# A change to a kernel

A Trainium2 kernel in Tile. Each change is traced through the code before it is run; then its result is given, and at the end why.

## The inputs

From the reference program:

~~~python
D_MODEL = 1024
BATCH = 1
SEQ = 1024
DEPTH = 2
CTX_LEN = 256
GRID_W = 64
HEAD_DIM = 64
D_MIX = D_MODEL
D_LRU = D_MIX // 2
LRU_BLOCKS = D_LRU // HEAD_DIM
LRU_BLOCK = D_LRU // LRU_BLOCKS
LRU_CONV_W = 4
LRU_PAD = (2, 1)
LRU_C = 8.0
GA_HEADS = D_MIX // 4 // HEAD_DIM
GA_KV = GA_HEADS // 2
WA_HEADS = D_MIX // 4 // HEAD_DIM
WA_KV = WA_HEADS // 2
WINDOW = 128
Q_BLOCK = 128
D_FF = 2816
FFN_CONV_W = 3
FFN_PAD = (1, 1)
ROPE_BASE = 10000.0
EPS = 1e-6
NEG_INF = -1e30
ATTN_SCALE = HEAD_DIM ** -0.5
IN_SPLITS = (D_LRU, D_LRU, GA_HEADS * HEAD_DIM, GA_KV * HEAD_DIM, GA_KV * HEAD_DIM,
             WA_HEADS * HEAD_DIM, WA_KV * HEAD_DIM, WA_KV * HEAD_DIM)
D_IN = sum(IN_SPLITS)
kernel_name = "hymba_style_rglru_gqa_swa_convffn_dit"
_drawn_inputs = setup_inputs
def setup_inputs(seed: int = 0) -> dict:
    key = jax.random.key(seed)
    ks = jax.random.split(key, 26)
    f32 = jnp.float32
    def nrm(k, shape, s):
        return jax.random.normal(k, shape, f32) * s
    u = jax.random.uniform(ks[12], (DEPTH, 2, D_LRU), f32, 0.9, 0.999)
    a0 = u ** (1.0 / LRU_C)
    lam = jnp.log(a0) - jnp.log1p(-a0)
    return {
        "x": nrm(ks[0], (BATCH, SEQ, D_MODEL), 1.0),
        "c": nrm(ks[1], (BATCH, D_MODEL), 1.0),
        "ctx": nrm(ks[2], (BATCH, CTX_LEN, D_MODEL), 1.0),
        "c_ctx": nrm(ks[3], (D_MODEL,), 1.0),
        "w_mod": nrm(ks[4], (DEPTH, D_MODEL, 6 * D_MODEL), 0.5 * D_MODEL ** -0.5),
        "b_mod": nrm(ks[5], (DEPTH, 6 * D_MODEL), 0.02),
        "norm1_g": 1.0 + nrm(ks[6], (DEPTH, D_MODEL), 0.05),
        "w_in": nrm(ks[7], (DEPTH, D_MODEL, D_IN), D_MODEL ** -0.5),
        "lru_conv_w": nrm(ks[8], (DEPTH, LRU_CONV_W, D_LRU), LRU_CONV_W ** -0.5),
        "lru_conv_b": nrm(ks[9], (DEPTH, D_LRU), 0.01),
        "lru_w_a": nrm(ks[10], (DEPTH, 2, LRU_BLOCKS, LRU_BLOCK, LRU_BLOCK), LRU_BLOCK ** -0.5),
        "lru_b_a": nrm(ks[11], (DEPTH, 2, D_LRU), 0.01),
        "lru_w_x": nrm(ks[13], (DEPTH, 2, LRU_BLOCKS, LRU_BLOCK, LRU_BLOCK), LRU_BLOCK ** -0.5),
        "lru_b_x": nrm(ks[14], (DEPTH, 2, D_LRU), 0.01),
        "lru_lam": lam,
        "ga_q_norm_g": 1.0 + nrm(ks[15], (DEPTH, HEAD_DIM), 0.05),
        "ga_k_norm_g": 1.0 + nrm(ks[16], (DEPTH, HEAD_DIM), 0.05),
        "wa_sink": nrm(ks[17], (DEPTH, WA_HEADS), 0.5),
        "w_out": nrm(ks[18], (DEPTH, D_MIX, D_MODEL), D_MIX ** -0.5),
        "norm2_g": 1.0 + nrm(ks[19], (DEPTH, D_MODEL), 0.05),
        "w_up": nrm(ks[20], (DEPTH, D_MODEL, 2 * D_FF), D_MODEL ** -0.5),
        "ffn_conv_w": nrm(ks[21], (DEPTH, FFN_CONV_W, 2 * D_FF), FFN_CONV_W ** -0.5),
        "ffn_conv_b": nrm(ks[22], (DEPTH, 2 * D_FF), 0.01),
        "w_down": nrm(ks[23], (DEPTH, D_FF, D_MODEL), D_FF ** -0.5),
        "final_norm_g": 1.0 + nrm(ks[24], (D_MODEL,), 0.05),
    }
def setup_inputs(seed=0):
    import zlib
    import numpy as np
    out = dict(_drawn_inputs(seed))
    spreads = {}
    factors = {'lru_b_a': 45.345,
     'lru_b_x': 24.375,
     'ga_q_norm_g': 8.0,
     'ga_k_norm_g': 8.0,
     'wa_sink': 64.0,
     'norm2_g': 3.007,
     'ffn_conv_b': 8.0}
    for name, (base, spread) in spreads.items():
        noise = np.random.default_rng([zlib.crc32(name.encode()), seed]).standard_normal(out[name].shape)
        drawn = base * np.exp(spread * noise) if base else spread * noise
        out[name] = jnp.asarray(drawn.astype(out[name].dtype))
    for name, factor in factors.items():
        out[name] = (out[name] * factor).astype(out[name].dtype)
    return out
~~~

## The kernel

This version passes the check below. Parts that the changes do not touch are left out, as marked.

~~~python
import math
from contextlib import ExitStack
import numpy as np
import concourse.bass as bass
import concourse.tile as tile
from concourse import mybir
F32 = mybir.dt.float32
F32R = mybir.dt.float32r
BF16 = mybir.dt.bfloat16
AF = mybir.ActivationFunctionType
OP = mybir.AluOpType
AX = mybir.AxisListType
P = 128
D = 1024
KT = D // P
SEQ = 1024
CTX = 256
TOK = SEQ + CTX
DEPTH = 2
HD = 64
DFF = 2816
NH = DFF // P
EPS = 1e-6
CHUNKS = {"c": (0, CTX), "A": (CTX, 512), "B": (CTX + 512, 512), "B0": (CTX + 512, 256), "B1": (CTX + 768, 256)}
PAD = 1288
PC, PL = 2, 260
NROW = 116
O_N1, O_N2, O_CW, O_CB, O_BA, O_BX, O_LAM, O_BM, O_FG = 0, 8, 16, 32, 36, 44, 52, 60, 108
SB0 = 16640
SB_END = 229368
class Region:
    def __init__(self, b, base, size):
        self.b, self.base, self.size, self.at = b, base, size, 0
    def take(self, name, shape, dtype=F32):
        t = self.b.sb(name, shape, dtype, self.base + self.at)
        n = int(np.prod(shape[1:])) * (2 if dtype == BF16 else 4)
        self.at += (n + 31) // 32 * 32
        assert self.at <= self.size, (name, self.at, self.size)
        return t
class Builder:
    def __init__(self, tc, io):
        self.tc, self.nc, self.io = tc, tc.nc, io
        self.n = 0
        self.ps_i = {}
    def sb(self, name, shape, dtype, off):
        self.n += 1
        return self.nc.alloc_sbuf_tensor_at(f"{name}_{self.n}", list(shape), dtype, offset=off).ap()
    def bank(self, ring):
        i = self.ps_i.get(ring, 0)
        self.ps_i[ring] = i + 1
        return self.banks[ring[i % len(ring)]]
    def act(self, out, in_, func=AF.Copy, **kw):
        return self.nc.scalar.activation(out, in_, func, **kw)
    def mm(self, out, lhsT, rhs, start, stop):
        return self.nc.tensor.matmul(out, lhsT, rhs, start=start, stop=stop)
    def tr(self, out, in_, n=P):
        return self.nc.tensor.transpose(out, in_, self.ident[:n, :n])
    def stt(self, out, in0, scalar, in1, op0, op1, eng=None):
        return (eng or self.nc.vector).scalar_tensor_tensor(out, in0, scalar, in1, op0=op0, op1=op1)
    def split(self, hi, lo, src, pool_lo=False):
        self.act(hi, src)
        if pool_lo:
            self.nc.gpsimd.tensor_tensor(lo, src, hi.bitcast(F32), op=OP.subtract)
        else:
            self.nc.vector.tensor_sub(lo, src, hi.bitcast(F32))
    def gemm(self, out, terms):
        n = len(terms) * 3
        i = 0
        for (wh, wl), (xh, xl) in terms:
            for a, b in ((wh, xh), (wh, xl), (wl, xh)):
                self.mm(out, a, b, i == 0, i == n - 1)
                i += 1
    def layout(self):
        at = SB0
        def reg(size):
            nonlocal at
            r = Region(self, at, size)
            at += size
            return r
        self.rc = reg(15840)
        self.A0 = at; at += 40 * 2048
        self.H0 = at; at += 8 * 5120
# ... lines 83 to 89 left out
    def wslot(self, off=None):
        if off is None:
            off = self.W0 + (self.w_i % 6) * 4096
            self.w_i += 1
        return self.sb("w", [P, 1024], F32R, off)
    def rawslot(self):
        t = self.sb("raw", [P, 1024], F32, self.R0 + (self.r_i % 2) * 4096)
        self.r_i += 1
        return t
    def weight(self, src, kk, n, offs=(None, None), pool_lo=True):
        raw = self.rawslot()
        self.nc.sync.dma_start(raw.rearrange("p (k n) -> p k n", k=kk), src)
        hi, lo = self.wslot(offs[0]), self.wslot(offs[1])
        self.split(hi, lo, raw, pool_lo=pool_lo)
        return hi.rearrange("p (k n) -> p k n", k=kk), lo.rearrange("p (k n) -> p k n", k=kk)
    def xtile(self, k, ch):
        if ch == "c":
            t = self.sb("ac", [P, 2, CTX], F32R, self.A0 + (32 + k) * 2048)
            return t[:, 0], t[:, 1]
        i = (0 if ch == "A" else 16) + 2 * k
        return tuple(self.sb("a", [P, 512], F32R, self.A0 + (i + j) * 2048) for j in range(2))
    def xlo(self, k, ch):
        if ch == "c":
            return self.A0 + (32 + k) * 2048 + 1024
        return self.A0 + ((0 if ch == "A" else 16) + 2 * k + 1) * 2048
    def new_x(self, chunks):
        return {ch: [self.xtile(k, ch) for k in range(KT)] for ch in chunks}
    def constants(self):
        nc, io, rc = self.nc, self.io, self.rc
        cst = self.sb("cst", [P, 516 + 128], F32, self.X0)
        nc.sync.dma_start(cst, io["cst"])
        self.ident = rc.take("ident", [P, P])
        nc.vector.tensor_copy(self.ident, cst[:, 0:128])
        self.identb = rc.take("identb", [P, P], BF16)
        nc.vector.tensor_copy(self.identb, cst[:, 0:128])
        self.masks = rc.take("masks", [P, 4, P], BF16)
        nc.vector.tensor_copy(self.masks.rearrange("p a b -> p (a b)"), cst[:, 128:640])
        self.bm = rc.take("bm", [P, 4])
        nc.vector.tensor_copy(self.bm, cst[:, 640:644])
        self.ones = rc.take("ones", [P, 1])
        nc.vector.memset(self.ones, 1.0)
        self.epsc = rc.take("epsc", [P, 1])
        nc.vector.memset(self.epsc, EPS)
        self.rope_at = rc.base + rc.at
        rc.take("rope", [P, 8, 2, HD])
        self.pcol = [rc.take("pcol", [P, NROW]) for _ in range(DEPTH)]
        self.fcol = [rc.take("fcol", [P, 4, 44]) for _ in range(DEPTH)]
        self.mod = [rc.take("mod", [P, 6, 2, KT]) for _ in range(DEPTH)]
        self.gs = [rc.take("gs", [P, 2, 2, KT]) for _ in range(DEPTH)]
        self.cond = rc.take("cond", [P, KT, 32])
        self.lcol = rc.take("lcol", [P, DEPTH, 4, 8])
        self.qkg = [rc.take("qkg", [P, 2, HD]) for _ in range(DEPTH)]
        self.sink = [rc.take("sink", [P, 4]) for _ in range(DEPTH)]
        self.small = [rc.take("small", [P, 60]) for _ in range(4)]
        self.mt = [rc.take("mt", [P, 32]) for _ in range(3)]
    def load_x(self, ch):
        nc, io = self.nc, self.io
        c0, n = CHUNKS[ch]
        src = io["ctx"][0] if ch == "c" else io["x"][0, c0 - CTX:c0 - CTX + n]
        o = self.A0 + {"A": 24, "B": 16, "c": 32}[ch] * 2048
        toks = []
        for b in range(n // P):
            t = self.sb("xt", [P, D], F32, o + b * 4096)
            nc.sync.dma_start(t, src[b * P:(b + 1) * P, :])
            toks.append(t)
        for k in range(KT):
            ps = self.bank((0, 1, 2, 3) if ch == "A" else (4, 5))
            for b, t in enumerate(toks):
                self.tr(ps[:, b * P:(b + 1) * P], t[:, k * P:(k + 1) * P])
            dst = self.h[k][:, c0:c0 + n]
            if k % 2:
                nc.vector.tensor_copy(dst, ps[:, :n])
            else:
                self.act(dst, ps[:, :n])
    def htiles(self):
        return [self.sb("h", [P, TOK], F32, self.H0 + k * 5120) for k in range(KT)]
    def load_rope(self):
        self.rope = self.sb("rope", [P, 8, 2, HD], F32, self.rope_at)
        self.nc.sync.dma_start(self.rope.rearrange("p t a d -> p t (a d)"),
                               self.io["rope"].rearrange("(t p) d -> p t d", p=P))
    def params_early(self):
        nc, io = self.nc, self.io
        craw = self.sb("craw", [16, P], F32, self.X0 + 4096)
        nc.sync.dma_start(craw[0:8], io["c"][0].rearrange("(k p) -> k p", p=P))
        nc.sync.dma_start(craw[8:16], io["c_ctx"].rearrange("(k p) -> k p", p=P))
        ps = self.bank((6,))
        self.tr(ps[:, :16], craw, 16)
        nc.vector.memset(self.cond, 0.0)
        self.act(self.cond[:, :, 0:2], ps[:, :16].rearrange("p (c k) -> p k c", c=2), AF.Silu)
    def params_load(self, l, o):
        nc, io = self.nc, self.io
        ra = self.sb("ra", [NROW, P], F32, o)
        rows = [(io["norm1_g"][l], O_N1, 8), (io["norm2_g"][l], O_N2, 8),
                (io["lru_conv_w"][l].rearrange("a b -> (a b)"), O_CW, 16),
                (io["lru_conv_b"][l], O_CB, 4),
                (io["lru_b_a"][l].rearrange("a b -> (a b)"), O_BA, 8),
                (io["lru_b_x"][l].rearrange("a b -> (a b)"), O_BX, 8),
                (io["lru_lam"][l].rearrange("a b -> (a b)"), O_LAM, 8),
                (io["b_mod"][l], O_BM, 48), (io["final_norm_g"], O_FG, 8)]
        for src, r, n in rows:
            nc.sync.dma_start(ra[r:r + n], src.rearrange("(k p) -> k p", p=P))
            yield
        rb = self.sb("rb", [88, 2, P], F32, o + 512)
        fw = io["ffn_conv_w"][l]
        nc.sync.dma_start(rb[:, 0], fw[0:2].rearrange("a (k p) -> (a k) p", p=P))
        nc.sync.dma_start(rb[0:44, 1], fw[2].rearrange("(k p) -> k p", p=P))
        nc.sync.dma_start(rb[44:88, 1], io["ffn_conv_b"][l].rearrange("(k p) -> k p", p=P))
        yield
        nc.sync.dma_start(self.qkg[l][:, 0], io["ga_q_norm_g"][l].partition_broadcast(P))
        nc.sync.dma_start(self.qkg[l][:, 1], io["ga_k_norm_g"][l].partition_broadcast(P))
        nc.sync.dma_start(self.sink[l], io["wa_sink"][l].partition_broadcast(P))
        yield
        ps = self.bank((4,))
        self.tr(ps[:, :NROW], ra, NROW)
        self.act(self.pcol[l], ps[:, :NROW])
        ps = self.bank((5,))
        for j in range(2):
            self.tr(ps[:, j * 88:(j + 1) * 88], rb[:, j], 88)
        self.act(self.fcol[l].rearrange("p a b -> p (a b)"), ps[:, :176])
        yield
    def lru_cols(self, l):
        nc = self.nc
        pc, lc = self.pcol[l], self.lcol[:, l]
        nc.vector.tensor_scalar(lc[:, 0:2].rearrange("p a b -> p (a b)"), pc[:, O_BA:O_BA + 16], 0.5, None,
                                op0=OP.mult)
        lam = pc[:, O_LAM:O_LAM + 8]
        s = self.small[3]
        e, z, z2, t, r = (s[:, 8 * i:8 * i + 8] for i in range(5))
# ... lines 218 to 220 left out
        self.act(e, e, AF.Exp)
        nc.vector.tensor_scalar(z, e, 2.0, None, op0=OP.add)
        nc.vector.reciprocal(z, z)
        nc.vector.tensor_tensor(z, z, e, op=OP.mult)
        nc.vector.tensor_tensor(z2, z, z, op=OP.mult)
        nc.vector.memset(t, 1.0 / 19.0)
        for n in range(17, 0, -2):
            nc.vector.tensor_tensor(t, t, z2, op=OP.mult)
            nc.vector.tensor_scalar(t, t, 1.0 / n, None, op0=OP.add)
        nc.vector.tensor_tensor(t, t, z, op=OP.mult)
        self.stt(t, t, 2.0, r, OP.mult, OP.add)
        nc.vector.tensor_scalar(lc[:, 2], t, 2.0, None, op0=OP.mult)
        nc.vector.tensor_scalar(lc[:, 3], t, -4.0, None, op0=OP.mult)
    def mod_step(self, l, step, raw=None):
        nc = self.nc
        j, k = divmod(step, KT)
        if raw is None:
            raw = self.rawslot()
        nc.sync.dma_start(raw, self.io["w_mod"][l][k * P:(k + 1) * P, j * D:(j + 1) * D])
        if k == 0:
            self.mod_ps = self.bank((7,))
        for g in range(4):
            self.nc.tensor.matmul(self.mod_ps[32 * g:32 * g + 32, :256], self.cond[:, k],
                                  raw[:, g * 256:(g + 1) * 256], start=(k == 0), stop=(k == KT - 1),
                                  tile_position=(0, 32 * g))
        if k < KT - 1:
            return
        s = self.sb("ms", [P, 256], F32, self.MS0)
        nc.vector.tensor_copy(s, self.mod_ps[:, :256])
        ps = self.bank((6,))
        for f in range(2):
            self.tr(ps[:, f * P:(f + 1) * P], s[:, f * P:(f + 1) * P])
        v = ps[:, :256].rearrange("p (f g c) -> p c g f", f=2, g=4)
        bm = self.pcol[l][:, O_BM + 8 * j:O_BM + 8 * j + 8].rearrange("p (g f) -> p g f", f=2)
        for c in range(2):
            nc.vector.tensor_tensor(self.mod[l][:, j, c].rearrange("p (g f) -> p g f", f=2), v[:, c], bm,
                                    op=OP.add)
        if j in (1, 4):
            w = 0 if j == 1 else 1
            g = self.pcol[l][:, (O_N1, O_N2)[w]:(O_N1, O_N2)[w] + 8]
            for c in range(2):
                self.stt(self.gs[l][:, w, c], self.mod[l][:, j, c], 1.0, g, OP.add, OP.mult)
    def mod_fill(self):
        for s in range(16, 48):
            self.mod_step(0, s, self.sb("mraw", [P, 1024], F32, self.X0 + 35872) if s < 32 else None)
            yield
    def rstd_from(self, out, v, t):
        nc = self.nc
        self.act(out, v, AF.Sqrt)
        nc.vector.reciprocal(out, out)
        nc.vector.tensor_tensor(t, out, out, op=OP.mult)
        nc.vector.tensor_tensor(t, t, v, op=OP.mult)
        nc.vector.tensor_scalar(t, t, -0.5, 1.5, op0=OP.mult, op1=OP.add)
        nc.vector.tensor_tensor(out, out, t, op=OP.mult)
    def stats_add(self, ch, k):
        nc = self.nc
        c0, n = CHUNKS[ch]
        src = self.h[k][:, c0:c0 + n]
        if k < 2:
            acc = self.sb("acc", [P, n], F32, self.T0 + 2048 * k)
            self.act(acc, src, AF.Square)
            self.acc = [acc] if k == 0 else self.acc + [acc]
        else:
            sq = self.sb("sq", [P, n], F32, self.T0 + 2048 * (2 + k % 3))
            self.act(sq, src, AF.Square)
            if k == 3:
                nc.gpsimd.tensor_tensor(self.acc[1], self.acc[1], sq, op=OP.add)
            else:
                nc.vector.tensor_add(self.acc[0], self.acc[0], sq)
            if k == 6:
                nc.vector.tensor_add(self.acc[0], self.acc[0], self.acc[1])
    def stats_fin(self, ch):
        nc = self.nc
        n = CHUNKS[ch][1]
        nb = n // P
        ps = self.bank((6,))
        for b in range(nb):
            self.mm(ps[:, b:b + 1], self.acc[0][:, b * P:(b + 1) * P], self.ones, True, True)
        s = self.small[{"A": 0, "B": 1, "c": 2, "B0": 1, "B1": 2}[ch]]
        v, y, t = s[:, 0:nb], s[:, 8:8 + nb], s[:, 16:16 + nb]
        nc.vector.tensor_scalar(v, ps[:, :nb], 1.0 / D, EPS, op0=OP.mult, op1=OP.add)
        self.rstd_from(y, v, t)
        return y
    def norm_apply(self, l, w, ch, x, y):
        nc = self.nc
        c0, n = CHUNKS[ch]
        c = 1 if ch == "c" else 0
        bc = self.bank((4, 5))
        for b in range(n // P):
            self.tr(bc[:, b * P:(b + 1) * P], y[:, b:b + 1].to_broadcast([P, P]))
        for k in range(KT):
            t = self.sb("nt", [P, n], F32, self.xlo(k, ch))
            sh = self.mod[l][:, 3 * w, c, k:k + 1]
            self.stt(t, self.h[k][:, c0:c0 + n], self.gs[l][:, w, c, k:k + 1], bc[:, :n], OP.mult, OP.mult)
            hi, lo = x[k]
            if k in (2, 5):
                self.act(t, t, AF.Identity, bias=sh)
                self.act(hi, t)
                nc.gpsimd.tensor_tensor(lo, t, hi.bitcast(F32), op=OP.subtract)
                continue
            self.act(hi, t, AF.Identity, bias=sh)
            self.stt(lo, t, sh, hi.bitcast(F32), OP.add, OP.subtract)
    def stats(self, ch):
        for k in range(KT):
            self.stats_add(ch, k)
        return self.stats_fin(ch)
    def norm(self, l, w, ch, x):
        self.norm_apply(l, w, ch, x, self.stats(ch))
    def load_bd(self, l):
        nc = self.nc
        bd = self.sb("bd", [P, 2, 2, 4, P], F32, self.H0 + 6 * 5120)
        nc.gpsimd.memset(bd, 0.0)
        for a, name in ((0, "lru_w_a"), (1, "lru_w_x")):
            for o in range(2):
                for d in range(2):
                    src = self.io[name][l, d].rearrange("(t o) c e -> o c t e", o=2)[o]
                    nc.sync.dma_start(bd[64 * o:64 * o + 64, a, d, :, 64 * o:64 * o + 64], src)
        self.bd = bd
    def proj(self, l, i, ch, x, w, ring):
        n = CHUNKS[ch][1]
        ps = self.bank(ring)
        self.gemm(ps[:, :n], [((w[0][:, k], w[1][:, k]), x[ch][k]) for k in range(KT)])
        return i, ch, ps[:, :n]
    def lru_evac(self, l, i, ch, ps):
        ct, gate = divmod(i, 2)
        c0, n = CHUNKS[ch]
        if not gate:
            r = self.lru_raw(ct)
            p0 = PC if ch == "c" else PL + c0 - CTX
            self.act(r[:, p0:p0 + n], ps)
        else:
            self.act(self.lru_gate(ct)[:, c0:c0 + n], ps, AF.Gelu_apprx_tanh)
    def lslot(self, i, w=TOK):
        return self.sb("lru", [P, w], F32, self.X0 + i * 5120 + (32 if i else 0))
    def lru_raw(self, ct):
        if ct not in self.raws:
            r = self.raws[ct] = self.lslot(0, PAD)
            for a, b in ((0, 2), (258, 260), (1284, 1286)):
                self.nc.gpsimd.memset(r[:, a:b], 0.0)
        return self.raws[ct]
    def lru_gate(self, ct):
        if ct not in self.gates:
            self.gates[ct] = self.lslot(2)
        return self.gates[ct]
    def lru_conv(self, l, ct):
        pc = self.pcol[l]
        r = self.raws[ct]
        u = self.lslot(1)
        cw = lambda i: pc[:, O_CW + 4 * i + ct:O_CW + 4 * i + ct + 1]
        for p0, c0, n in ((PC, 0, CTX), (PL, CTX, SEQ)):
            self.act(u[:, c0:c0 + n], r[:, p0:p0 + n], AF.Identity, bias=pc[:, O_CB + ct:O_CB + ct + 1],
                     scale=cw(2))
            for i, s in ((0, -2), (1, -1), (3, 1)):
                self.stt(u[:, c0:c0 + n], r[:, p0 + s:p0 + s + n], cw(i), u[:, c0:c0 + n], OP.mult, OP.add)
        return u
    def lru(self, l, ct, u):
# ... lines 377 to 379 left out
        for d in range(2):
            j = 4 * d + ct
            A, B, C = (self.lslot(3 + (self.lru_i + q) % 4) for q in range(3))
            self.lru_i += 3
            for dst, a in ((A, 0), (B, 1)):
                for ch in ("c", "A", "B"):
                    c0, n = CHUNKS[ch]
                    ps = self.bank((4, 5))
                    self.mm(ps[:, :n], self.bd[:, a, d, ct], u[:, c0:c0 + n], True, True)
                    self.act(dst[:, c0:c0 + n], ps[:, :n], AF.Tanh, scale=0.5, bias=lc[:, a, j:j + 1])
            self.act(C, A, AF.Tanh, scale=lc[:, 2, j:j + 1], bias=lc[:, 2, j:j + 1])
            self.act(A, A, AF.Exp, scale=lc[:, 3, j:j + 1], bias=lc[:, 3, j:j + 1])
            self.stt(C, A, 1.0, C, OP.add, OP.mult)
            nc.vector.tensor_scalar(A, C, -1.0, 1.0, op0=OP.mult, op1=OP.add)
            self.stt(C, A, 1.0, C, OP.add, OP.mult)
            self.act(C, C, AF.Sqrt, scale=0.25)
            self.stt(B, B, 1.0, u, OP.add, OP.mult)
            nc.vector.tensor_tensor(B, B, C, op=OP.mult)
            scan = nc.vector.tensor_tensor_scan
            if d == 0:
                scan(C, A, B, 0.0, OP.mult, OP.add)
            else:
                scan(C[:, :CTX][:, ::-1], A[:, :CTX][:, ::-1], B[:, :CTX][:, ::-1], 0.0, OP.mult, OP.add)
                scan(C[:, CTX:][:, ::-1], A[:, CTX:][:, ::-1], B[:, CTX:][:, ::-1], C[:, 0:1], OP.mult, OP.add)
            hs.append(C)
        self.hs = hs
    def lru_out(self, l, ct):
        nc = self.nc
        c0 = 0 if l < DEPTH - 1 else CTX
        hs = self.hs
        y = self.sb("ya", [P, TOK], F32, self.H0 + ct * 5120)
        nc.vector.tensor_add(y[:, c0:], hs[0][:, c0:], hs[1][:, c0:])
        nc.vector.tensor_mul(y[:, c0:], y[:, c0:], self.gates[ct][:, c0:])
        self.ya[ct] = y
    def lru_weight(self, l, i, pool_lo=True):
        win = self.io["w_in"][l].rearrange("(k p) n -> p k n", p=P)
        c = (i % 2) * 512 + (i // 2) * P
        return self.weight(win[:, :, c:c + P], 8, P, pool_lo=pool_lo)
    def first_weights(self, l):
        return {i: self.lru_weight(l, i, i > 0) for i in range(3)}
    def in_proj(self, l, x, wc, fillers):
        nc, io = self.nc, self.io
        need = l < DEPTH - 1
        win = io["w_in"][l].rearrange("(k p) n -> p k n", p=P)
        self.raws, self.gates, self.ya, self.lru_i = {}, {}, {}, 0
        def save(ks):
            c0 = 0 if need else CTX
            for k in ks:
                nc.sync.dma_start(self.hsp[k][:, c0:], self.h[k][:, c0:])
        save((6, 7))
        self.load_bd(l)
        wp = {}
        def load(grp):
            ex = {1: (self.X0, self.X0 + 35872), 3: (self.X0 + 10240, self.X0 + 14336)}
            wp[grp] = [self.weight(win[:, 4 * q:4 * q + 4, 1024 + 256 * grp:1280 + 256 * grp], 4, 256,
                                   ex[grp] if q and grp in ex else (None, None), pool_lo=grp != 1)
                       for q in range(2)]
        done = set()
        for ct in range(4):
            for i in (2 * ct, 2 * ct + 1):
                if i not in wc:
                    wc[i] = self.lru_weight(l, i)
                if i == 7:
                    load(0)
                for ch in ("A", "B", "c"):
                    if ch == "c" and i % 2 and not need:
                        continue
                    for i2 in ((0, 1, 2) if (i, ch) == (0, "A") else (i,)):
                        if (i2, ch) not in done:
                            done.add((i2, ch))
                            ps = self.proj(l, i2, ch, x, wc[i2], (i2,) if (i, ch) == (0, "A") else (3, 0, 1, 2))
                            if (ct, i2) == (0, 2):
# ... lines 452 to 454 left out
                    if ch != "B":
                        next(fillers, None)
                if i % 2 == 0:
                    u = self.lru_conv(l, ct)
# ... lines 459 to 507 left out
        need = l < DEPTH - 1
# ... lines 509 to 529 left out
    def global_qk(self, l):
        self.RT, self.RN = self.X0 + 30208, 2
        self.rms_heads(l)
        qs = [(self.gq[t // 5][:, t % 5:t % 5 + n], t, n) for t, n in ((2, 2), (4, 1), (5, 2), (7, 2), (9, 1))]
        self.apply_rope([(self.gk[:, 2:6], 2, 4), (self.gk[:, 6:10], 6, 4)], 2)
        self.apply_rope(qs, 4)
# ... lines 536 to 549 left out
    def kv_prep(self, g, K, V, idx):
# ... lines 551 to 553 left out
        KA, KB = (self.sb("K", [P, TOK], F32R, ko + 5120 * j) for j in range(2))
# ... lines 555 to 573 left out
    def tt2(self, dtype=F32R):
        self.t2_i += 1
        return self.sb("t2", [P, 512], dtype, self.TT + 2048 * (self.t2_i % 2))
    def prologue(self, l, kind, g, q, ctxq, unit):
        nc = self.nc
        KA = unit["kv"][0]
# ... lines 580 to 583 left out
        QA, QB = (self.sb("Q", [P, 4, P], F32R, qo + 2048 * j) for j in range(2))
        Q = self.gq if kind == "g" else self.wq
# ... lines 586 to 592 left out
        ps = self.bank((6, 7))
# ... lines 594 to 602 left out
        mt = self.mt[i]
# ... lines 604 to 641 left out
        ps = self.bank((6, 7))
# ... lines 643 to 647 left out
    def main(self, l, kind, g, q, ctxq, unit, mix, tick):
        nc = self.nc
        KA, KB, Vt = unit["kv"]
        QA, QB = unit["Q"]
# ... lines 652 to 663 left out
        O = self.bank((4, 5))
# ... lines 665 to 702 left out
    def finish(self, kind, g, q, ctxq, O, late, mix):
# ... lines 704 to 708 left out
        R = self.sb("R", [P, 256], F32, self.RY)
# ... lines 710 to 722 left out
    def attention_begin(self, l):
        need = l < DEPTH - 1
# ... lines 725 to 745 left out
        while self.ready < 1:
            next(self.preps)
    def prep_all(self, l):
        for un in self.units:
            kind, g, q, c = un
            idx = 2 * (kind == "w") + g
            if len(self.kvs) <= idx:
                K, V = (self.gk, self.gv) if kind == "g" else (self.wk, self.wv)
                yield from self.kv_prep(g, K, V, idx)
            unit = {"kv": self.kvs[idx]}
            self.state.append(unit)
            yield from self.prologue(l, kind, g, q, c, unit)
            self.ready += 1
            yield
    def attention(self, l, mix):
        units = self.units
        self.RT, self.RN = self.A0 + 30 * 2048, 2
        side = iter(())
        steps = 9
        def tick(left):
            i = self.cur
            next(side, None)
            if self.ready >= min(i + 3, len(units)):
                return
            need = (i + 2 - self.ready) * steps - self.done
            if i + 2 < len(units) and units[i + 1][:2] != units[i][:2]:
                need += 4
            for _ in range(max(2, -(-need // (left + 1)))):
                if self.ready >= min(i + 3, len(units)):
                    return
                r = self.ready
                with self.tc.high_priority(200):
                    next(self.preps, None)
                self.done = 0 if self.ready > r else self.done + 1
        self.done = 0
        for i, un in enumerate(units):
            self.cur = i
            while self.ready <= i:
                next(self.preps)
                self.done = 0
            self.main(l, *un, self.state[i], mix, tick)
            if i < 4:
                self.mix_lru(l, i, mix)
            if i == 4:
                side = self.load_window(l)
            if i == len(units) // 2 - 3:
                for _ in side:
                    pass
        for _ in self.pend:
            pass
    def mix_lru(self, l, ct, mix):
        for ch in mix:
            c0, n = CHUNKS[ch]
            hi, lo = mix[ch][ct]
            self.split(hi, lo, self.ya[ct][:, c0:c0 + n])
    def load_window(self, l):
        nc = self.nc
        need = l < DEPTH - 1
        hs = lambda i, shape: self.sb("wq", shape, F32, self.H0 + i * 5120)
        self.wq = [hs(0, [P, 5, 256]), hs(1, [P, 5, 256])]
        self.wk, self.wv = hs(2, [P, 10, P]), hs(3, [P, 10, P])
        q0 = 0 if need else 2
        nc.sync.dma_start(self.wk, self.wsp[1, :, :, 0:P].rearrange("t p n -> p t n"))
        nc.sync.dma_start(self.wv, self.wsp[1, :, :, P:].rearrange("t p n -> p t n"))
        nc.sync.dma_start(self.wq[0][:, q0:], self.wsp[0, q0:5].rearrange("t p n -> p t n"))
        nc.sync.dma_start(self.wq[1], self.wsp[0, 5:].rearrange("t p n -> p t n"))
        yield
        for w in ((self.wk[:, 2:6], 2, 4), (self.wk[:, 6:10], 6, 4)):
            self.apply_rope([w], 2)
            yield
        for t, n in ((2, 2), (4, 1), (5, 2), (7, 2), (9, 1)):
            self.apply_rope([(self.wq[t // 5][:, t % 5:t % 5 + n], t, n)], 4)
            yield
    def out_proj(self, l, mix, chunks):
        nc, io = self.nc, self.io
        wout = io["w_out"][l].rearrange("(k p) n -> p k n", p=P)
        c0 = 0 if "c" in chunks else CTX
        self.h = self.htiles()
        for k in range(KT):
            nc.sync.dma_start(self.h[k][:, c0:], self.hsp[k][:, c0:])
        def one(n, ch, w):
            c0, m = CHUNKS[ch]
            ps = self.bank((0, 1, 2, 3))[:, :m]
            self.gemm(ps, [((w[0][:, k], w[1][:, k]), mix[ch][k]) for k in range(KT)])
            hv = self.h[n][:, c0:c0 + m]
            self.stt(hv, ps, self.mod[l][:, 2, 1 if ch == "c" else 0, n:n + 1], hv, OP.mult, OP.add)
        for n in range(5):
            w = self.weight(wout[:, :, n * P:(n + 1) * P], 8, P, pool_lo=n > 1)
            for ch in chunks:
                one(n, ch, w)
        ws = [self.weight(wout[:, :, n * P:(n + 1) * P], 8, P,
                          tuple(self.X0 + 4096 * (2 * (n - 5) + j) for j in range(2))) for n in range(5, 8)]
        x = self.new_x(chunks)
        for ch in chunks:
            for n in range(5, 8):
                one(n, ch, ws[n - 5])
            self.norm(l, 1, ch, x[ch])
        return x
    def ffn(self, l, x, chunks, fillers):
        nc, io = self.nc, self.io
        cs = "c" in chunks
        wup = io["w_up"][l].rearrange("(k p) n -> p k n", p=P)
        wdn = io["w_down"][l]
        fc = self.fcol[l]
        X = self.X0
        raws = [self.sb("fr", [P, PAD], F32, X + (4 + j) * 5152) for j in range(2)]
        for r in raws:
            for a, b in ((0, 2), (258, 260), (1284, 1286)):
                nc.gpsimd.memset(r[:, a:b], 0.0)
        a0 = PC if cs else PL
        a1 = PL + SEQ
        order = ("A", "B", "c") if cs else ("A", "B")
        ys, cv = {}, {}
        def fetch(j, z):
            if z < 2:
                t = z * NH + j
                return self.weight(wup[:, :, t * P:(t + 1) * P], 8, P)
            raw = self.rawslot()
            nc.sync.dma_start(raw, wdn[j * P:(j + 1) * P, :])
            hi, lo = self.wslot(), self.wslot()
            self.split(hi, lo, raw, pool_lo=True)
            return hi, lo
        stages = [(j, z) for j in range(NH) for z in (0, 1)]
        for j in range(NH - 3):
            stages.insert(3 * j + 4, (j, 2))
        stages += [(j, 2) for j in range(NH - 3, NH)]
        got = {}
        def weights(j, z):
            i = stages.index((j, z))
            for s in stages[i:i + 2]:
                if s not in got:
                    got[s] = fetch(*s)
            return got[j, z]
        def up(j, z):
            wh, wl = weights(j, z)
            for ch in order:
                c0, n = CHUNKS[ch]
                ps = self.bank((0, 1, 2, 3))[:, :n]
                self.gemm(ps, [((wh[:, k], wl[:, k]), x[ch][k]) for k in range(KT)])
                p0 = PC if ch == "c" else PL + c0 - CTX
                self.act(raws[z][:, p0:p0 + n], ps)
        def conv(j, z):
            t = z * NH + j
            c = self.sb("cv", [P, PAD], F32, X + (6 + z) * 5152)
            r = raws[z]
            self.act(c[:, a0:a1], r[:, a0:a1], AF.Identity, scale=fc[:, 1, t:t + 1], bias=fc[:, 3, t:t + 1])
            self.stt(c[:, a0:a1], r[:, a0 - 1:a1 - 1], fc[:, 0, t:t + 1], c[:, a0:a1], OP.mult, OP.add)
            self.stt(c[:, a0:a1], r[:, a0 + 1:a1 + 1], fc[:, 2, t:t + 1], c[:, a0:a1], OP.mult, OP.add)
            cv[j, z] = c[:, a0:a1]
            if z == 0:
                self.act(cv[j, 0], cv[j, 0], AF.Silu)
                return
            g = cv[j, 0]
            nc.vector.tensor_mul(g, g, cv[j, 1])
            yo = X + 2 * (j % 2) * 5152 if j < NH - 1 else self.A0 + 32 * 2048
            yh, yl = (self.sb("y", [P, PAD], F32R, yo + q * 5152) for q in range(2))
            self.split(yh[:, a0:a1], yl[:, a0:a1], g)
            ys[j] = (yh, yl)
        def add(ps, n, ch):
            c0, m = CHUNKS[ch]
            hv = self.h[n][:, c0:c0 + m]
            self.stt(hv, ps, self.mod[l][:, 5, 1 if ch == "c" else 0, n:n + 1], hv, OP.mult, OP.add)
        def term(j, n, ch):
            c0, m = CHUNKS[ch]
            p0 = PC if ch == "c" else PL + c0 - CTX
            hi, lo = got[j, 2]
            yh, yl = ys[j]
            return (hi[:, n * P:(n + 1) * P], lo[:, n * P:(n + 1) * P]), (yh[:, p0:p0 + m], yl[:, p0:p0 + m])
        def down(js, parts, ring, after=None):
            for j in js:
                weights(j, 2)
            for ch in parts:
                for n in range(KT):
                    ps = self.bank(ring[ch] if after else ring)[:, :CHUNKS[ch][1]]
                    self.gemm(ps, [term(j, n, ch) for j in js])
                    add(ps, n, ch)
                if after is not None:
                    after(ch)
        for j in range(NH):
            up(j, 0)
            next(fillers, None)
            conv(j, 0)
            up(j, 1)
            next(fillers, None)
            if j == NH - 2:
                next(fillers, None)
            if j == NH - 1:
                conv(j, 1)
            if 0 < j < NH - 2:
                down((j - 1,), order, (4, 5, 6))
            if j < NH - 1:
                conv(j, 1)
        down((NH - 3,), order, (0, 1, 2, 3, 4, 5))
        ring = {ch: (3, 7) if ch == "c" else (0, 1, 2, 3, 7) for ch in CHUNKS}
        return lambda after: down((NH - 2, NH - 1), order if cs else ("A", "B0", "B1"), ring, after)
    def final(self, ch):
        nc = self.nc
        c0, n = CHUNKS[ch]
        t0 = c0 // P - 2
        fg = self.pcol[0]
        hg = []
        for k in range(KT):
            self.stats_add(ch, k)
            t = self.sb("hg", [P, 512], F32, self.A0 + 2048 * (k + (0 if ch == "A" else 8)) + (1024 if ch == "B1" else 0))
            t = t[:, :n]
            self.act(t, self.h[k][:, c0:c0 + n], AF.Copy, scale=fg[:, O_FG + k:O_FG + k + 1])
            hg.append(t)
        out = [self.sb("ot", [P, D], F32, self.A0 + 2048 * (16 + 2 * (t0 + b))) for b in range(n // P)]
        for half in range(2):
            for b in range(n // P):
                ps = self.bank((4, 5, 7))
                for q in range(4):
                    self.tr(ps[:, q * P:(q + 1) * P], hg[4 * half + q][:, b * P:(b + 1) * P])
                self.act(out[b][:, half * 512:half * 512 + 512], ps)
        y = self.stats_fin(ch)
        for b in range(n // P):
            o = out[b]
            nc.vector.tensor_scalar(o, o, y[:, b:b + 1], None, op0=OP.mult)
            r0 = c0 - CTX + b * P
            nc.sync.dma_start(self.io["out"][0, r0:r0 + P, :], o)
    def build(self, ctx):
        tc, nc, io = self.tc, self.nc, self.io
        pp = ctx.enter_context(tc.tile_pool(name="ps", bufs=1, space=bass.MemoryType.PSUM))
        self.banks = [pp.tile([P, 512], F32, name=f"bank{i}", tag=f"bank{i}") for i in range(8)]
        self.hsp = nc.dram_tensor("h_spill", [KT, P, TOK], F32).ap()
        self.wsp = nc.dram_tensor("w_spill", [2, 10, P, 256], F32).ap()
        self.layout()
        self.constants()
        self.mr = [self.rc.take("mr", [P, 4, 2], F32R) for _ in range(3)]
        self.MS0 = self.rc.base + self.rc.at
        self.rc.at += 2048
        assert self.rc.at <= self.rc.size, self.rc.at
        self.T0 = self.X0 + 30944
        self.params_early()
        self.h = self.htiles()
        self.load_x("A")
        for k in range(KT):
            self.stats_add("A", k)
        loads = self.params_load(0, self.X0 + 4608)
        for s in range(16):
            next(loads, None)
            next(loads, None)
            if s == 7:
                for _ in loads:
                    pass
            self.mod_step(0, s, self.sb("mraw", [P, 1024], F32, self.X0 + 8704 + 4096 * (s % 5)))
            if s == 8:
                y = self.stats_fin("A")
            if s == 7:
                self.lru_cols(0)
        first = self.first_weights(0)
        x = self.new_x(("A", "B", "c"))
        self.norm_apply(0, 0, "A", x["A"], y)
        self.load_x("B")
        self.norm(0, 0, "B", x["B"])
        self.load_x("c")
        self.norm(0, 0, "c", x["c"])
        self.load_rope()
        for l in range(DEPTH):
            need = l < DEPTH - 1
            chunks = ("A", "B", "c") if need else ("A", "B")
            if l:
                first = self.first_weights(l)
            self.in_proj(l, x, first, self.mod_fill() if l == 0 else iter(()))
            mix = self.new_x(chunks)
            self.attention(l, mix)
            rope = self.sb("mraw", [P, 1024], F32, self.rope_at)
            x = self.out_proj(l, mix, chunks)
            fill = (self.mod_step(l + 1, s, rope) for s in range(48)) if need else iter(())
            last = self.ffn(l, x, chunks, fill)
            for _ in fill:
                pass
            if need:
                x = self.new_x(("A", "B", "c"))
                last(lambda ch: self.norm(l + 1, 0, ch, x[ch]))
                self.load_rope()
            else:
                last(lambda ch: self.final(ch))
def host_constants():
    cst = np.zeros((P, 644), np.float32)
    cst[:, :128] = np.eye(P, dtype=np.float32)
    r, c = np.meshgrid(np.arange(P), np.arange(P), indexing="ij")
    neg = np.float32(-1e30)
    cst[:, 128:256] = np.where(c > r, neg, np.float32(0))
    cst[:, 256:512] = neg
    cst[:, 512:640] = np.where(c < r, neg, np.float32(0))
    for i in range(4):
        cst[2 * i:2 * i + 2, 640 + i] = 1
    inv = np.float32(10000.0) ** (-np.arange(16, dtype=np.float32) / np.float32(16))
    t = np.arange(SEQ)
    row, col = (t // 64).astype(np.float32), (t % 64).astype(np.float32)
    ang = np.concatenate([row[:, None] * inv, col[:, None] * inv], -1).astype(np.float32)
    co, si = np.cos(ang), np.sin(ang)
    rope = np.concatenate([co, co, -si, si], -1).astype(np.float32)
    return {"cst": cst, "rope": rope}
_INS = ["x", "c", "ctx", "c_ctx", "w_mod", "b_mod", "norm1_g", "w_in", "lru_conv_w", "lru_conv_b", "lru_w_a",
        "lru_b_a", "lru_w_x", "lru_b_x", "lru_lam", "ga_q_norm_g", "ga_k_norm_g", "wa_sink", "w_out", "norm2_g",
        "w_up", "ffn_conv_w", "ffn_conv_b", "w_down", "final_norm_g"]
def kernel(**inputs):
    import concourse.bacc as bacc
    from concourse.bass_utils import run_bass_kernel_spmd
    nc = bacc.Bacc("TRN2", target_bir_lowering=False, num_devices=1)
    arrays, io = {}, {}
    for name, a in [(n, inputs[n]) for n in _INS] + list(host_constants().items()):
        a = np.ascontiguousarray(a)
        arrays[f"in_{name}"] = a
        io[name] = nc.dram_tensor(f"in_{name}", a.shape, mybir.dt.from_np(a.dtype), kind="ExternalInput").ap()
    io["out"] = nc.dram_tensor("out_0", (1, SEQ, D), F32, kind="ExternalOutput").ap()
# ... lines 1054 to 1058 left out
~~~

## The check

Each version is built for the chip and then run in the instruction-level simulator with its race detector on. The run must end, and the outputs must be finite and agree with the reference within bounds. A version can fail by a data race, a semaphore race, a deadlock, NaN or inf, wrong values, a read of memory that it has not written, or a refusal by the build. The simulator fills memory that was never written with NaN and refuses most reads of bytes that still belong to an earlier tile. Tile gives a tile its slot at its first write; tiles of one tag take their slots in the order in which the code first writes them, while other ready work may be reordered; a deadlock over slots is found when the kernel is built.

## Change 1, to the kernel above

~~~diff
--- before.py
+++ after.py
@@ -128,6 +128,8 @@
         nc.vector.tensor_copy(self.bm, cst[:, 640:644])
         self.ones = rc.take("ones", [P, 1])
         nc.vector.memset(self.ones, 1.0)
+        self.ones32 = rc.take("ones32", [P, 32])
+        nc.vector.memset(self.ones32, 1.0)
         self.epsc = rc.take("epsc", [P, 1])
         nc.vector.memset(self.epsc, EPS)
         self.rope_at = rc.base + rc.at
@@ -260,6 +262,59 @@
             g = self.pcol[l][:, (O_N1, O_N2)[w]:(O_N1, O_N2)[w] + 8]
             for c in range(2):
                 self.stt(self.gs[l][:, w, c], self.mod[l][:, j, c], 1.0, g, OP.add, OP.mult)
+    def mod_rows(self, l):
+        nc = self.nc
+        pc = self.pcol[l]
+        todo, raws = [], {}
+        for j in range(6):
+            cs = range(2 if j < 2 or l < DEPTH - 1 else 1)
+            w = 512 // len(cs)
+            todo += [(j, cs, w, c0, k) for c0 in range(0, D, w) for k in range(KT)]
+        def load(i):
+            if i >= len(todo):
+                return
+            j, cs, w, c0, k = todo[i]
+            o = (self.MS0, self.rope_at + 2048)[i % 2]
+            raws[i] = self.sb("mraw", [P, w], F32, o)
+            nc.sync.dma_start(raws[i], self.io["w_mod"][l][k * P:(k + 1) * P, j * D + c0:j * D + c0 + w])
+        load(0)
+        load(1)
+        for i, (j, cs, w, c0, k) in enumerate(todo):
+            yield
+            raw = raws.pop(i)
+            if k == 0:
+                acc = [self.sb("macc", [P, w], F32, self.rope_at + 1024 * c) for c in cs]
+            for c in cs:
+                col = self.cond[:, k, c:c + 1]
+                if k == 0:
+                    nc.vector.tensor_scalar(acc[c], raw, col, None, op0=OP.mult)
+                else:
+                    self.stt(acc[c], raw, col, acc[c], OP.mult, OP.add)
+            load(i + 2)
+            if k < KT - 1:
+                continue
+            yield
+            ng = w // P
+            ps = self.bank((7,))
+            for c in cs:
+                for g in range(4):
+                    o = (g % ng) * P
+                    nc.tensor.matmul(ps[32 * g:32 * g + 32, c * P:(c + 1) * P], self.ones32,
+                                     acc[c][:, o:o + P], start=True, stop=True, tile_position=(0, 32 * g))
+            s = self.sb("ms", [P, 256], F32, self.rope_at)[:, :P * len(cs)]
+            nc.vector.tensor_copy(s, ps[:, :P * len(cs)])
+            yield
+            ps = self.bank((7,))
+            n0 = c0 // P
+            for c in cs:
+                self.tr(ps[:, c * P:(c + 1) * P], s[:, c * P:(c + 1) * P])
+            for c in cs:
+                v = ps[:, c * P:(c + 1) * P].rearrange("p (g r) -> p r g", g=4)[:, 0, :ng]
+                m = self.mod[l][:, j, c, n0:n0 + ng]
+                nc.vector.tensor_tensor(m, v, pc[:, O_BM + 8 * j + n0:O_BM + 8 * j + n0 + ng], op=OP.add)
+                if j in (1, 4):
+                    q = (O_N1 if j == 1 else O_N2) + n0
+                    self.stt(self.gs[l][:, j // 4, c, n0:n0 + ng], m, 1.0, pc[:, q:q + ng], OP.add, OP.mult)
     def mod_fill(self):
         for s in range(16, 48):
             self.mod_step(0, s, self.sb("mraw", [P, 1024], F32, self.X0 + 35872) if s < 32 else None)
@@ -283,7 +338,7 @@
         else:
             sq = self.sb("sq", [P, n], F32, self.T0 + 2048 * (2 + k % 3))
             self.act(sq, src, AF.Square)
-            if k == 3:
+            if k in (3, 5):
                 nc.gpsimd.tensor_tensor(self.acc[1], self.acc[1], sq, op=OP.add)
             else:
                 nc.vector.tensor_add(self.acc[0], self.acc[0], sq)
@@ -919,16 +974,14 @@
                     ps = self.bank(ring[ch] if after else ring)[:, :CHUNKS[ch][1]]
                     self.gemm(ps, [term(j, n, ch) for j in js])
                     add(ps, n, ch)
+                    if n in (1, 4, 7):
+                        next(fillers, None)
                 if after is not None:
                     after(ch)
         for j in range(NH):
             up(j, 0)
-            next(fillers, None)
             conv(j, 0)
             up(j, 1)
-            next(fillers, None)
-            if j == NH - 2:
-                next(fillers, None)
             if j == NH - 1:
                 conv(j, 1)
             if 0 < j < NH - 2:
@@ -1009,9 +1062,8 @@
             self.in_proj(l, x, first, self.mod_fill() if l == 0 else iter(()))
             mix = self.new_x(chunks)
             self.attention(l, mix)
-            rope = self.sb("mraw", [P, 1024], F32, self.rope_at)
             x = self.out_proj(l, mix, chunks)
-            fill = (self.mod_step(l + 1, s, rope) for s in range(48)) if need else iter(())
+            fill = self.mod_rows(l + 1) if need else iter(())
             last = self.ffn(l, x, chunks, fill)
             for _ in fill:
                 pass
~~~

### Trace

1. The hunks, in order.
- `constants`: new `ones32` [128, 32] fp32 from region `rc`, set to 1.0; every later `rc` address moves up by 128 bytes.
- New generator `mod_rows`: raw tiles at `MS0` and `rope_at + 2048`, `macc` at `rope_at + 1024*c`, `ms` at `rope_at`, PSUM bank 7, writes to `mod[l]` and `gs[l]`.
- `stats_add`: the add for k = 5 moves from VectorE `acc[0]` to GpSimd `acc[1]`.
- `ffn`: `next(fillers)` leaves the j loop and enters `down` at n = 1, 4, 7.
- `build`: the `rope` scratch alias goes; `fill` becomes `mod_rows(l + 1)`.

2. Does `rc` (15840 bytes) hold 128 more? Each take is rounded up to 32 bytes.
- ident 512, identb 256, masks 1024, bm 32, ones 32, ones32 128, epsc 32, rope 4096: 6112.
- pcol 2×480 (464 rounded), fcol 2×704, mod 2×384, gs 2×128: 3392, running total 9504.
- cond 1024, lcol 256, qkg 2×512, sink 2×32, small 4×256, mt 3×128: 3776, running total 13280.
- mr 3×32 = 96, then 2048 for `MS0`: 15424.
15424 ≤ 15840, so `assert self.rc.at <= self.rc.size` holds with 416 bytes spare.

3. The `stats_add` change. `acc[0]` takes k = 0, 2, 4, 6, 7; `acc[1]` takes k = 1, 3, 5. The fold `if k == 6` is traced after the k = 5 add and reads the tile it wrote, so each square is counted once. The GpSimd operands are all SBUF. The `sq` slot 2 + 5%3 = 4 is the one k = 2 used, as before.

4. The work list for l = 1. `cs = range(2 if j < 2 or l < DEPTH - 1 else 1)`: j = 0, 1 give w = 256, four column blocks, 32 items each; j = 2..5 give w = 512, two blocks, 16 items each. That is 128 items in 16 blocks. Layer 1 runs chunks A and B only in `out_proj` and `ffn`, so c = 1 of j ≥ 2 is never read. Yields: 128 + 2×16 = 160.

5. How far do the fillers get? `down` runs for j = 1..19 in the loop and once after it: 20 calls × 3 chunks × 3 = 180 calls to `next`. The generator ends at call 161, in the 18th `down`, whose ring is (4, 5, 6). Bank 7 is in the ring of the final `last` call only, by which time `fill` is empty. `mod[1]` and `gs[1]` are complete before `self.norm(l + 1, 0, ...)`. The chunk-level bank use closes here.

6. SBUF bytes. With w = 256, acc[0] is rope_at+0..1024, acc[1] +1024..2048, the odd raw +2048..3072. With w = 512, acc[0] is +0..2048, the odd raw +2048..4096, the even raw fills the 2048 bytes of `MS0`. `load(i + 2)` is traced after the last read of `raws.pop(i)` in the same slot. `s` overlays the acc bytes, and it is written after the matmuls that read them; the next `macc` is written after the transposes that read `s`. Each name is written in full before it is read: `s[:, :P*len(cs)]` is copied from columns that four 32-partition matmuls cover. `cond[:, k, c:c+1]` comes from `params_early`. `load_rope` rewrites the rope bytes after `last`. No stale read appears.

7. The new matmul's shapes. The line is `nc.tensor.matmul(ps[32*g:32*g+32, c*P:(c+1)*P], self.ones32, acc[c][:, o:o+P], start=True, stop=True, tile_position=(0, 32*g))`. `ones32` is lhsT [128, 32], `acc` is rhs [128, 128], the output is [32, 128] at partition 32g, matching the column tile. All operands are fp32 SBUF, output in PSUM. It computes out[m, n] = Σp acc[p, o+n], the sum over the 128 rows of `w_mod` in the k tile, repeated on 32 partitions. Since `acc[c][p, :]` = Σk raw_k[p, :]·cond[p, k, c], this is the full contraction over 1024 features.

8. Two groups in one bank and quadrant. For c = 1 the `start=True` matmul clears the written-bits of bank 7 in quadrant g, after c = 0 wrote columns 0..127. The Trainium skill, "PSUM — Partial Sum Buffer", states that such a matmul clears bits and leaves data, and that the bytes stay readable. Every group here is a single matmul, so nothing accumulates onto a cleared bit. All eight use row tile 0, so no two row tiles share the bank.

9. Indices after the transpose. `s[32g + r, c*128 + n]` = result at column c0 + (g % ng)·128 + n. After `tr`, `ps[n, c*128 + 32g + r]` holds it. `rearrange("p (g r) -> p r g", g=4)[:, 0, :ng]` picks r = 0, g < ng, which is feature c0 + g·128 + p, tile n0 + g.
- First block: j = 0, c0 = 0, ng = 2, tiles 0..1, bias columns 60..61.
- Middle: j = 1, c0 = 768, n0 = 6, bias columns 74..75, `gs[:, 0, c, 6:8]` with `O_N1 + 6`.
- j = 4, c0 = 512: ng = 4, n0 = 4, `gs[:, 1, 0, 4:8]` with `O_N2 + 4` = 12..15.
- Last: j = 5, c0 = 512, bias columns 104..107, just below `O_FG` = 108.
These agree with `mod_step`, whose tile index is 2g + f = column/128. The `tensor_tensor` has one PSUM input and one SBUF input.

10. Who writes `pcol[1]`? `mod_rows` reads `pc = self.pcol[1]`. The printed code calls `params_load` only as `params_load(0, ...)`; the call for layer 1 lies in lines left out (partly `in_proj`, `attention_begin`). What matters is when it runs relative to the first read. The old first read came at step 7, filler call 8, in j = 3 of `ffn`. The new first read comes at call 11 (eight item yields, two block yields, then the add), in the second `down`, at j = 2. The printed `ffn` and `out_proj` hold no `params_load`, and the old fill generator called `mod_step` alone, so no write to `pcol[1]` can sit between j = 2 and j = 3. The writer precedes `ffn` in both versions.

11. Neighbours and removed waits. The new VectorE ops have their SBUF inputs starting at partition 0, the same quadrant, and sit between `add` calls on banks 4..6. `tensor_copy(s, ps)` and the later transposes use the same bank-7 tile, so the write follows the read. The removed lines carried no manual wait. Bank 6 loses its filler use. The two-slot DMA chain waits only on earlier-traced VectorE reads, so no cycle forms.

12. Weighing. Space fits, the sums and indices reproduce `mod_step`, and the filler ends before bank 7 is reused. The riskiest new access is `s` written over `acc[0]` at `rope_at`, with the next `macc` written over `s`. The first is closed by `nc.vector.tensor_copy(s, ps[:, :P * len(cs)])`, which reads the output of all the matmuls that read `acc`. The second comes on VectorE after the adds that read the transposes of `s`. The version is expected to pass.

Verdict before the run: it passes the check (chance of passing: 80 in 100).

### Result

The version passed the check.

## Why change 1 passed

A near version read memory that it had not written, or went out of bounds:

~~~text
RuntimeError: Attempt to read data for sbuf tensor macc_1063_7176 (id: 1068) accessed memory that's potentially conflicting with
  - macc_1060_7162 (line 47, 
~~~

From that version to this one:

~~~diff
--- before.py
+++ after.py
@@ -265,6 +265,6 @@
     def mod_rows(self, l):
         nc = self.nc
-        pc, eng = self.pcol[l], nc.gpsimd
-        todo = []
+        pc = self.pcol[l]
+        todo, raws = [], {}
         for j in range(6):
             cs = range(2 if j < 2 or l < DEPTH - 1 else 1)
@@ -272,19 +272,24 @@
             todo += [(j, cs, w, c0, k) for c0 in range(0, D, w) for k in range(KT)]
         def load(i):
+            if i >= len(todo):
+                return
             j, cs, w, c0, k = todo[i]
-            raw = self.sb("mraw", [P, w], F32, self.MS0)
-            nc.sync.dma_start(raw, self.io["w_mod"][l][k * P:(k + 1) * P, j * D + c0:j * D + c0 + w])
-            return raw
-        raw = load(0)
+            o = (self.MS0, self.rope_at + 2048)[i % 2]
+            raws[i] = self.sb("mraw", [P, w], F32, o)
+            nc.sync.dma_start(raws[i], self.io["w_mod"][l][k * P:(k + 1) * P, j * D + c0:j * D + c0 + w])
+        load(0)
+        load(1)
         for i, (j, cs, w, c0, k) in enumerate(todo):
             yield
-            acc = [self.sb("macc", [P, w], F32, self.rope_at + 1024 * c) for c in cs]
+            raw = raws.pop(i)
+            if k == 0:
+                acc = [self.sb("macc", [P, w], F32, self.rope_at + 1024 * c) for c in cs]
             for c in cs:
-                t = self.sb("mt", [P, w], F32, self.rope_at + 2048) if k else acc[c]
-                eng.tensor_scalar(t, raw, self.cond[:, k, c:c + 1], None, op0=OP.mult)
-                if k:
-                    eng.tensor_tensor(acc[c], acc[c], t, op=OP.add)
-            if i + 1 < len(todo):
-                raw = load(i + 1)
+                col = self.cond[:, k, c:c + 1]
+                if k == 0:
+                    nc.vector.tensor_scalar(acc[c], raw, col, None, op0=OP.mult)
+                else:
+                    self.stt(acc[c], raw, col, acc[c], OP.mult, OP.add)
+            load(i + 2)
             if k < KT - 1:
                 continue
@@ -970,5 +975,5 @@
                     self.gemm(ps, [term(j, n, ch) for j in js])
                     add(ps, n, ch)
-                    if n in (1, 3, 5, 7):
+                    if n in (1, 4, 7):
                         next(fillers, None)
                 if after is not None:
~~~

The accumulator in `mod_rows` is the place most open to a break. `self.sb` makes a new name at every call, even at an old address. The rule comes from the check and its message: the simulator refuses most reads of bytes that still belong to an earlier tile.

This version takes the tiles once per block: `if k == 0: acc = [self.sb("macc", ...) for c in cs]`. It fills them with `nc.vector.tensor_scalar(acc[c], raw, col, None, op0=OP.mult)`. For k = 1..7, `self.stt(acc[c], raw, col, acc[c], ...)` reads the name that k = 0 wrote.

The near version ran the `self.sb("macc", ...)` line on every trip. At k = 1, `eng.tensor_tensor(acc[c], acc[c], t, op=OP.add)` read a new `macc` whose bytes at `rope_at` had been written under the k = 0 name. The message names that pair: `macc_1063_7176` against `macc_1060_7162`. The gap of three fits the code, since the second `macc` of k = 0 and one `mraw` likely lie between them. Both names cover the same bytes, so on a chip that read may have given the right sum (not run).

The other overlays hold the same way: `ms` and each `mraw` are written under their own name before the read. The simulator pass settles nothing about the chip.

The trace in hindsight. The forecast was right. Step 6 decided it, but it never quoted `if k == 0: acc = [...]`, the guard whose absence broke the near version. Step 12 ranked the `s` overlay riskiest instead.

Step 6 is false in one claim, "Each name is written in full": `ms` has 256 columns, and for j ≥ 2 only 128 are written. Only those 128 are read, so nothing follows.

Step 7 misnames what the matmul sums: "the sum over the 128 rows of `w_mod` in the k tile" is the sum over the 128 partitions of `acc`, which already holds all eight k tiles weighted by `cond`, as its next sentence says. Step 11's "only on earlier-traced VectorE reads" is too narrow: the first 2048-byte load into `MS0` overwrites `y` of `finish`, which `self.act` in `split` reads on ScalarE. That read is traced earlier too, so no cycle follows.

The counts recompute: 15424 of 15840 bytes, 128 items, 160 yields, 180 calls, the end at call 161, first `pcol[1]` read at call 11.

Step 10 rested on left-out lines for the writer of `pcol[1]`. The pass settles that doubt, and the space doubt, for the simulator.

To carry over. When a new loop accumulates into a tile made at a fixed address by a helper that gives a new name per call, check that the tile is made once per sum, outside the accumulating trips, and that its first access under that name is a write.
